# A change to a kernel

A Trainium2 kernel in raw Bass. Each change is traced through the code before it is run; then its result is given, and at the end why.

## The inputs

From the reference program:

~~~python
D_MODEL = 1024
BATCH = 1
SEQ = 128
DEPTH = 2
DEC_BATCH = 1
DEC_SEQ = 512
PAST_LEN = 128
GRID_W = 64
N_MOD = 6
EPS = 1e-6
N_HEADS = 8
N_KV_HEADS = 2
HEAD_DIM = 64
ATTN_W = N_HEADS * HEAD_DIM
KV_W = N_KV_HEADS * HEAD_DIM
Q_BLOCK = 128
ROPE_THETA = 10000.0
HY_CH = 256
HY_GROUPS = 4
HY_SHORT = 3
HY_BANDS = 16
HY_EMB = 1 + 2 * HY_BANDS
HY_FFN = 64
HY_FILTER_STD = 0.01
HY_DECAY_MIN = 3.07
HY_DECAY_MAX = 15.35
SG_W = 256
SG_GROUPS = 4
SG_GROUP_W = SG_W // SG_GROUPS
CHUNK = 128
MIX_W = ATTN_W + HY_CH + SG_W
Q_END = ATTN_W
K_END = Q_END + KV_W
V_END = K_END + KV_W
HY_END = V_END + 3 * HY_CH
IN_W = HY_END + 2 * SG_W
PEER_HEADS = 8
N_KEYS = 128
N_EXPERTS = N_KEYS * N_KEYS
PEER_KEY_DIM = 128
PEER_HALF = PEER_KEY_DIM // 2
PEER_TOPK = 16
TOKEN_BLOCK = 128
kernel_name = 'hyena_gmlp_gqa_peer_prefix_dit_step'
F32 = jnp.float32
~~~

The reference program's inputs, by name, type and shape:

~~~text
x_prompt: float32 [1, 128, 1024]
x_sample: float32 [1, 512, 1024]
cache_k: float32 [1, 2, 128, 2, 64]
cache_v: float32 [1, 2, 128, 2, 64]
c: float32 [1, 1024]
c_ctx: float32 [1024]
norm_mix_g: float32 [2, 1024]
norm_ffn_g: float32 [2, 1024]
ada_w: float32 [2, 1024, 6144]
ada_b: float32 [2, 6144]
w_in: float32 [2, 1024, 2048]
w_out: float32 [2, 1024, 1024]
q_norm_g: float32 [2, 64]
k_norm_g: float32 [2, 64]
hy_conv_w: float32 [2, 3, 768]
hy_conv_b: float32 [2, 768]
hy_fw1: float32 [2, 33, 64]
hy_fb1: float32 [2, 64]
hy_freq1: float32 [2, 64]
hy_fw2: float32 [2, 64, 64]
hy_fb2: float32 [2, 64]
hy_freq2: float32 [2, 64]
hy_fw3: float32 [2, 64, 512]
hy_decay: float32 [2, 2, 256]
hy_skip: float32 [2, 256]
sg_norm_g: float32 [2, 256]
sg_w: float32 [2, 4, 128, 128]
sg_b: float32 [2, 4, 128]
peer_wq: float32 [2, 1024, 1024]
peer_keys: float32 [2, 8, 2, 128, 64]
peer_u: float32 [2, 16384, 1024]
peer_v: float32 [2, 16384, 1024]
~~~

## The kernel

This version passes the check below. Parts that the changes do not touch are left out, as marked.

~~~python
from contextlib import ExitStack
import numpy as np
import concourse.bass as bass
from concourse import mybir
F32 = mybir.dt.float32
U32 = mybir.dt.uint32
ALU = mybir.AluOpType
ACT = mybir.ActivationFunctionType
AX = mybir.AxisListType
P = 128
D_MODEL = 1024
DEPTH = 2
LAT = 512
CTX = 128
TOK = LAT + CTX
# ... lines 16 to 24 left out
SG_W = 256
PEER_HEADS = 8
N_KEYS = 128
TOPK = 16
N_EXPERTS = N_KEYS * N_KEYS
KC = D_MODEL // P
TILES = TOK // P
LAT_TILES = LAT // P
N_MOD_BLOCKS = 6 * D_MODEL // 512
BLOCK = 2048
SLOTS = 4
ROWS = 4
IDX_PLACES = 4
L_, C_ = 0, 1
WIDTH = (LAT, CTX)
COLS = (slice(0, LAT), slice(LAT, TOK))
NT = (LAT_TILES, 1)
# ... lines 42 to 61 left out
ATT_UNITS = tuple(8 * n for n in NT)
def attention_jobs(l, st):
    n_units = ATT_UNITS[st]
    jobs = [("fence", l, st, 0), ("as", l, st, 0), ("as", l, st, 1)]
    for n in range(n_units):
# ... lines 67 to 72 stand in the diff
        for word in text.split():
            kind, n = word.split(":")
            out.append((kind, l, st, int(n)))
        return out
    if st == C_:
        jobs = js("mod:0 mod:1 modT:0 mod:2 modT:1 mod:3 modT:2 mod:4 modT:3 rms:0 mod:5 modT:4 f1:0 mod:6 modT:5 f2:0 "
                  "mod:7 modT:6 f3:4 mod:8 modT:7 hf:4 mod:9 modT:8 mod:10 modT:9 mod:11 modT:10 modT:11")
        jobs += js("qk:0 vt:4 hs:0 hy:0 ko:0 hy:1 hy:2 hy:3 hy:4 hy:5 su:0 ut:0 su:1 qk:1 sp:0 hs:1 qk:2 hs:2 qk:3 sp:1 "
                   "hs:3 qk:4 df:4 hs:4 cv:0 cv:1")
    else:
        jobs = js("rms:0 f1:0 f2:0 f3:0 f3:1 f3:2 f3:3 hf:0 hf:1 hf:2 hf:3 "
                  "qk:0 vt:0 hs:0 vt:1 vt:2 rot:0 vt:3 hy:0 ck:0 hy:1 hy:2 hy:3 hy:4 hy:5 su:0 ut:0 su:1 ut:1 "
                  "qk:1 sp:0 hs:1 qk:2 rot:1 hs:2 qk:3 rot:2 hs:3 qk:4 rot:3 hs:4 sp:1 df:0 rot:4 df:1 df:2 df:3 cv:0 cv:1")
    jobs += attention_jobs(l, st)
    jobs += [("wo", l, st, j) for j in range(KC)] + [("rms", l, st, 1)] + [("wq", l, st, j) for j in range(KC)]
# ... lines 88 to 97 stand in the diff
GROUP_TILE0 = tuple(u // PEER_HEADS for u in UNIT0)
PER_PIECE = 2
PIECES = TOPK // PER_PIECE
PICK_LINKS = (0, 5, 10, 16, 20, 23, 27)
PICK_PARTS = len(PICK_LINKS) - 1
def step_jobs(grp, u):
    n, jobs = UNITS[grp], []
    jobs += [("open", grp, u - 1, 0)] if u % PEER_HEADS == 1 else []
    jobs += [("stage", grp, u + 1, 0)] if u + 1 < n else []
    for p in range(PIECES):
        jobs += [("dot", grp, u, p)] if u < n else []
        jobs += [("add", grp, u - 1, p)] if u else []
        jobs += [("pick", grp, u + 1, p)] if u + 1 < n and p < PICK_PARTS else []
    jobs += [("weigh", grp, u, 0)] if u < n else []
    jobs += [("gexp", grp, u + 1, 0)] if u + 1 < n else []
    jobs += [("close", grp, u - 1, 0)] if u and u % PEER_HEADS == 0 else []
    return jobs
def expert_jobs(grp, steps):
    return [job for u in steps for job in step_jobs(grp, u)]
# ... lines 117 to 135 stand in the diff
    else:
        _a = 0
# ... lines 138 to 145 stand in the diff
NUMBER, _count = {}, {}
for _job in ORDER:
    NUMBER[_job] = _count.get(_job[0], 0)
    _count[_job[0]] = NUMBER[_job] + 1
def done(*job):
    return NUMBER[job] + 1
READ = {"rms": "stat_read", "mod": "modrow_ready", "modT": "mod_ready", "f1": "arg_ready", "f2": "arg_ready",
        "f3": "ab_ready", "hf": "filt_ready", "qk": "qg_ready", "vt": "vt_read", "hs": "hs_read", "rot": "rot_ready",
        "hy": "hy_read", "ck": "ck_ready", "ko": "ko_ready", "su": "su_ready", "ut": "ut_ready", "sp": "sp_ready",
        "df": "y_ready", "cv": "cv_ready", "wo": "x_ready", "wq": "pq_ready", "tok": "tok_ready", "ka": "key0_read",
        "kb": "key1_read"}
BANKED = [j for j in ORDER if j[0] in READ]
BANK = {j: 2 + i % 6 for i, j in enumerate(BANKED)}
BANK_BEFORE = {j: BANKED[i - 6] for i, j in enumerate(BANKED) if i >= 6}
def read_value(job):
    kind, l, st, n = job
    return 2 * NUMBER[job] + (1 if kind == "f1" else 2) if kind in ("f1", "f2") else NUMBER[job] + 1
STREAM = []
for _l in range(DEPTH):
    for _st in (C_, L_):
        def _b(kind, i, sem, *job):
            STREAM.append(((kind, _l, _st, i), (sem, done(job[0], _l, _st, job[1]))))
# ... lines 168 to 174 left out
        for _i, _sem, *_job in ((0, "vt_mm", "vt", _last), (1, "vt_mm", "vt", _last), (2, "hy_mm", "hy", 1),
# ... lines 176 to 189 left out
def mixer_peer_kernel(nc, xT_in, cT_in, cache_k, cache_v, ada, win, wout, wq, dft, dft_ctx, small, wide, decays,
                      fw12, featsT, sgw, keysT, rope, consts, peer_u, peer_v,
                      y_prompt, y_sample, new_k, new_v):
    with ExitStack() as ctx:
# ... lines 194 to 197 left out
        def grid(x, rows):
            return x.rearrange("p (a b) -> p a b", a=rows)
        ring = sb("ring", SLOTS * BLOCK)
        rows_ring = sb("rows_ring", 2 * ROWS * D_MODEL)
        xT = grid(sb("xT", KC * TOK)[:, :], KC)
        mix = grid(sb("mix", KC * TOK)[:, :], KC)
        hT, filt, gate_u, kT, qT, probs, probsT, scores, h_tok, raw, uT, x0, sin_arg, sin_out, filt_ab = ([] for _ in range(15))
        for st in (L_, C_):
# ... lines 206 to 210 left out
            at = [0]
# ... lines 212 to 252 left out
        sg_junk = sb("sg_junk", SG_W)
        sq = grid(sb("sq", 2 * LAT)[:, :], 2)
        ident = sb("ident", P)
        ones = sb("ones", P)
        head_ones = sb("head_ones", P)
        swap = sb("swap", P)
        tok_const = sb("tok_const", TILES + 1 + TOPK)
# ... lines 260 to 262 left out
        cos_sin = grid(sb("cos_sin", 2 * LAT)[:, :], 2)
        dft128 = grid(sb("dft128", 4 * P)[:, :], 4)
        csil = grid(sb("csil", 2 * KC)[:, :], KC)
# ... lines 266 to 277 left out
        rinv = small8[:, 20:22]
        topv = grid(sb("topv", 2 * TOPK)[:, :], 2)
        topi = grid(sb("topi", 2 * TOPK, U32)[:, :], 2)
        topf = grid(sb("topf", 2 * TOPK)[:, :], 2)
        best = sb("best", TOPK)
        pos = sb("pos", TOPK, U32)
        posij = grid(sb("posij", 2 * TOPK, U32)[:, :], 2)
        posf = grid(sb("posf", 2 * TOPK)[:, :], 2)
        picked = grid(sb("picked", 2 * TOPK)[:, :], 2)
        idxf = sb("idxf", TOPK)
        idx = [sb(f"idx{b}", TOPK, U32) for b in range(IDX_PLACES)]
        gate_e = sb("gate_e", TOPK)
        gate_s = sb("gate_s", 4)
        dots = sb("dots", TOPK)
        acts = sb("acts", TOPK)
        wts = sb("wts", TOPK)
        unit_cols = sb("unit_s", 2 * N_KEYS)
        unit_s = grid(unit_cols[:, :], 2)
# ... lines 296 to 301 stand in the diff
        acc8 = grid(psum_cols[:, 0:D_MODEL], KC)
        def slot(n):
# ... lines 304 to 310 stand in the diff
        qk_mm hsq_ready qg_ready hs_mm hs_read hr_ready qn_ready rot_mm rot_ready
        vt_mm vt_read sgr_ready sgn_ready su_mm su_ready sp_mm sp_ready
        hy_mm hy_read hy_conv gu_ready ut_mm ut_ready df_mm y_ready cv_mm cv_ready
        ck_mm ck_ready ko_mm ko_ready
        sc_mm max_ready exp_ready probs_ready pt_mm pt_ready pv_mm attn_ready
        wo_mm x_ready wq_mm pq_ready tok_mm tok_ready ka_mm kb_mm key0_read key1_read
# ... lines 317 to 321 left out
        landed = [sem(f"landed{k}") for k in range(SLOTS)]
        row_landed = [[sem(f"{name}_landed{k}") for k in range(ROWS)] for name in ("down", "up")]
        def qk_dst(st, n):
            if n:
                return qT[st][:, n - 1, :]
            return kT[L_][:, PAST:PAST + LAT] if st == L_ else kT[C_]
        def unit_of(st, n):
            c, half, t = n // (2 * NT[st]), n // NT[st] % 2, n % NT[st]
            return c, slice(64 * half, 64 * half + 64), t
        def att_bank(st, n):
            if st == C_:
                return psum_cols[:, 512 * (2 + n % 3):512 * (3 + n % 3)]
            return psum_cols[:, 1024 * (1 + n % 3):1024 * (2 + n % 3)]
        def out_bank(st, c):
            return psum[:, (0 if st == L_ else 6) + c % 2, :]
        def key_dst(st, i, half):
            return scores[st].rearrange("p (u h n) -> p u h n", h=2, n=N_KEYS)[:, 4 * i:4 * i + 4, half, :]
        KEYS = (PAST + LAT, CTX)
        HY_CHUNK = (2, 4, 3, 5, 0, 1)
# ... lines 341 to 348 stand in the diff
            return g - (GROUPS[grp][0] + 1) * PEER_HEADS
        def latent_tile(grp, tile):
            return tile - (GROUPS[grp][0] + 1)
        TOPK_LINKS = PICK_LINKS[-1]
        STEPS_BEFORE_PLAIN = (10, *range(16, TOPK_LINKS + 1))
# ... lines 354 to 363 stand in the diff
                    sp.wait_ge(s["cv_ready"], done("cv", l - 1, L_, 1))
                for dst, src in ((par[:], small[l]), (widep[:], wide[l]), (decay, decays[l]),
                                 (fw12_place, fw12[l][:, 0:2 * HY_FFN]), (fw3, fw12[l][:, 2 * HY_FFN:]), (sgwT, sgw[l]),
                                 (feats[C_], featsT[:, LAT:TOK]), (feats[L_], featsT[:, 0:LAT])):
                    sp.dma_start(dst, src).then_inc(s["small_loaded"], 16)
# ... lines 369 to 376 stand in the diff
                if kind == "keys":
                    sp.dma_start(slot(n)[:, 0:PEER_HEADS * N_KEYS], keysT[l]).then_inc(landed[n % SLOTS], 16)
                else:
                    src = dft[i] if kind in ("dft", "dftu") else {"ada": ada, "win": win, "wout": wout, "wq": wq}[kind][l][i]
                    sp.dma_start(slot(n), src).then_inc(landed[n % SLOTS], 16)
                if (kind, st, i) == ("wout", C_, 3):
                    sp.wait_ge(s["ko_ready"], l + 1)
                    sp.dma_start(new_k[l], k_out[:]).then_inc(s["cache_stored"], 16)
                    sp.wait_ge(s["vt_read"], done("vt", l, C_, LAT_TILES))
                    sp.dma_start(new_v[l], v_tok[:, LAT_TILES, :]).then_inc(s["cache_stored"], 16)
            sp.wait_ge(s["cache_stored"], 32 * DEPTH)
            for t in range(TILES):
                sp.wait_ge(s["y_copied"], t + 1)
                dst = y_sample[t * P:(t + 1) * P, :] if t < LAT_TILES else y_prompt
                sp.dma_start(dst, row(0, t % 2)).then_inc(y_stored[t % 2], 16)
            sp.wait_ge(y_stored[0], 16 * 3)
            sp.wait_ge(y_stored[1], 16 * 2)
        @block.gpsimd
        def _(pool):
            def fetch(table, grp, u, n, k):
                pool.wait_ge(s[("u_free", "v_free")[table]], (u + UNIT0[grp]) * TOPK + k + 1)
# ... lines 398 to 412 left out
            for grp in range(len(GROUPS)):
                step(grp, 0, 0)
                with pool.Fori(0, UNITS[grp] // IDX_PLACES - 1) as four:
                    for n in range(1, IDX_PLACES + 1):
                        step(grp, four * IDX_PLACES + n, n)
                for u in range(UNITS[grp] - IDX_PLACES + 1, UNITS[grp] + 1):
                    step(grp, u, u)
            for table in range(2):
                for k in range(ROWS):
                    pool.wait_ge(row_landed[table][k], 16 * (TOPK // ROWS) * sum(UNITS))
        def row_value(g, k):
            return g * (16 * (TOPK // ROWS)) + 16 * (k // ROWS + 1)
        @block.tensor
        def _(pe):
            def blk(kind, l, st, i):
                n = AT[kind, l, st, i]
                pe.wait_ge(landed[n % SLOTS], 16 * (n // SLOTS + 1))
# ... lines 430 to 435 stand in the diff
            def mod(l, st, n, g):
                for half in range(2):
                    w = blk("ada", l, st, 2 * n + half)
                    for j in range(4):
                        m = pe.matmul(g[0:2, 0:512], csil[:, 4 * half + j, :], w[:, j * 512:(j + 1) * 512],
                                      start=(half == 0 and j == 0), stop=(half == 1 and j == 3))
                m.then_inc(s["mod_mm"], 1)
            def modT(l, st, n, g):
                pe.wait_ge(s["modrow_ready"], done("mod", l, st, n))
                for j in range(4):
                    m = pe.transpose(g[:, 2 * j:2 * j + 2], mod_row[0:2, n % 2, j * P:(j + 1) * P], ident[0:2, 0:2])
                m.then_inc(s["modT_mm"], 1)
            def f1(l, st, n, g):
                pe.wait_ge(s["small_loaded"], 16 * 8 * (l + 1))
                pe.matmul(g[0:HY_FFN, 0:WIDTH[st]], fw1, feats[st], start=True, stop=True).then_inc(s["filt_mm"], 1)
            def f2(l, st, n, g):
                pe.wait_ge(s["sin_ready"], 2 * phase(l, st) + 1)
                pe.matmul(g[0:HY_FFN, 0:WIDTH[st]], fw2, sin_out[st][0:HY_FFN, 0, :], start=True, stop=True).then_inc(s["filt_mm"], 1)
            def f3(l, st, t, g):
                pe.wait_ge(s["sin_ready"], 2 * phase(l, st) + 2)
# ... lines 456 to 467 left out
            def hf(l, st, c, g):
                pe.wait_ge(s["ab_ready"], done("f3", l, st, TILE0[st] + NT[st] - 1))
                spectrum(l, st, c, g, lambda t, r: filt_ab[st][:, t, r, :], "dft").then_inc(s["hf_mm"], 1)
            def project(st, w, g, src, ready=None, first=0):
                for k in range(KC):
                    if ready:
                        pe.wait_ge(s[ready], first + k + 1)
# ... lines 475 to 482 left out
            def qk(l, st, n, g):
                w = half_of(blk("win", l, st, 0), 0) if n == 0 else half_of(blk("win", l, st, 6 + (n - 1) // 2), (n - 1) % 2)
                project(st, w, g, from_h(st), "h_ready", KC * NUMBER["rms", l, st, 0]).then_inc(s["qk_mm"], 1)
            def vt(l, st, t, g):
# ... lines 487 to 497 left out
            def hs(l, st, n, g):
                pe.wait_ge(s["hsq_ready"], done("qk", l, st, n))
                pe.matmul(g[:, 0:WIDTH[st]], head_ones[:], sq[:, n % 2, 0:WIDTH[st]], start=True, stop=True).then_inc(s["hs_mm"], 1)
            def rot(l, st, n, g):
                pe.wait_ge(s["qn_ready"], done("hs", l, st, n))
                pe.matmul(g, swap[:], qk_dst(st, n), start=True, stop=True).then_inc(s["rot_mm"], 1)
            def ck(l, st, n, g):
                pe.wait_ge(s["cache_loaded"], 32 * (l + 1))
                pe.transpose(g[:, 0:P], k_past[:], ident[:]).then_inc(s["ck_mm"], 1)
            def ko(l, st, n, g):
                pe.wait_ge(s["qn_ready"], done("hs", l, C_, 0))
                pe.transpose(g[:, 0:P], kT[C_], ident[:]).then_inc(s["ko_mm"], 1)
            def hy(l, st, i, g):
                project(st, half_of(blk("win", l, st, 2 + i // 2), i % 2), g, from_h(st)).then_inc(s["hy_mm"], 1)
            def su(l, st, j, g):
                project(st, half_of(blk("win", l, st, 5), j), g, from_h(st)).then_inc(s["su_mm"], 1)
            def ut(l, st, n, g):
                pe.wait_ge(s["gu_ready"], 2 * phase(l, st) + 2)
# ... lines 516 to 520 left out
            def sp_(l, st, j, g):
                pe.wait_ge(s["sgn_ready"], done("vt", l, st, TILE0[st] + NT[st] - 1))
# ... lines 523 to 528 left out
            def df(l, st, c, g):
                pe.wait_ge(s["ut_ready"], done("ut", l, st, NT[st] // 2 - 1 if st == L_ else 0))
                spectrum(l, st, c, g, lambda t, r: uT[st][:, t, :], "dftu").then_inc(s["df_mm"], 1)
            def cv(l, st, j, g):
                pe.wait_ge(s["y_ready"], done("df", l, st, TILE0[st] + NT[st] - 1))
# ... lines 534 to 543 left out
            def fence(l, st, n):
                if n == 0:
                    first = BANKED.index(("cv", l, st, 1)) + 1
                    for job in BANKED[first - 6:first]:
                        pe.wait_ge(s[READ[job[0]]], read_value(job))
                    if st == L_:
                        pe.wait_ge(s["rot_ready"], done("rot", l, st, 4))
                        pe.wait_ge(s["ck_ready"], l + 1)
                    else:
                        pe.wait_ge(s["qn_ready"], done("hs", l, st, 4))
                else:
                    pe.wait_ge(s["attn_ready"], 4 * phase(l, st) + 4)
                    pe.wait_ge(s["sp_ready"], done("sp", l, st, 1))
                    pe.wait_ge(s["cv_ready"], done("cv", l, st, 1))
            def att_scores(l, st, n):
                c, rows, t = unit_of(st, n)
                if n >= 3:
                    pe.wait_ge(s["pt_ready"], done("at", l, st, n - 3))
                g = att_bank(st, n)
                q = qT[st][rows, c, t * P:(t + 1) * P]
                if st == L_:
                    pe.matmul(g[:, 0:512], q, kT[st][rows, 0:512], start=True, stop=True)
                    m = pe.matmul(g[:, 512:TOK], q, kT[st][rows, 512:TOK], start=True, stop=True)
                else:
                    m = pe.matmul(g[:, 0:CTX], q, kT[st][rows, :], start=True, stop=True)
                m.then_inc(s["sc_mm"], 1)
# ... lines 570 to 576 stand in the diff
                pe.wait_ge(s["pt_ready"], done("at", l, st, n))
                if n % (2 * NT[st]) == 0 and c >= 2:
                    pe.wait_ge(s["attn_ready"], 4 * phase(l, st) + c - 1)
                blocks = [TILES, 0, 1, 2, 3] if st == L_ else [LAT_TILES]
                for i, b in enumerate(blocks):
                    m = pe.matmul(out_bank(st, c)[rows, t * P:(t + 1) * P], v_tok[:, b, rows], probsT[st][:, n % 2, i * P:(i + 1) * P],
                                  start=(i == 0), stop=(i == len(blocks) - 1))
                m.then_inc(s["pv_mm"], 1)
            def wo(l, st, j, g):
                project(st, half_of(blk("wout", l, st, j // 2), j % 2), g, from_mix(st)).then_inc(s["wo_mm"], 1)
            def wq_(l, st, j, g):
                project(st, half_of(blk("wq", l, st, j // 2), j % 2), g, from_h(st), "h_ready",
                        KC * NUMBER["rms", l, st, 1]).then_inc(s["wq_mm"], 1)
            def tok(l, st, i, g):
                t, half = i // 2, i % 2
                for k in range(4):
                    m = pe.transpose(g[:, k * P:(k + 1) * P], hT[st][:, 4 * half + k, t * P:(t + 1) * P], ident[:])
                m.then_inc(s["tok_mm"], 1)
            def key(l, st, i, g, half):
                t, h0 = i // 2, 4 * (i % 2)
                if i == 0 and half == 0:
                    pe.wait_ge(s["tok_ready"], done("tok", l, st, 2 * NT[st] - 1))
                    pe.wait_ge(s["pq_ready"], done("wq", l, st, KC - 1))
# ... lines 600 to 606 left out
            def open_tile(grp, tile):
                for b in range(2):
                    pe.matmul(acc[:, b, :], zeros[:], cos_sin[:, 0, :], start=True, stop=False)
            def add(grp, g, p):
                for k in range(PER_PIECE * p, PER_PIECE * (p + 1)):
                    pe.wait_ge(row_landed[1][k % ROWS], row_value(g, k))
                    pe.wait_ge(s["diag_ready"], latent_unit(grp, g) * TOPK + k + 1)
# ... lines 614 to 616 left out
            def close_tile(grp, tile):
                if GROUPS[grp][1] == L_:
                    for b in range(2):
                        m = pe.matmul(acc[:, b, :], zeros[:], cos_sin[:, 0, :], start=False, stop=True)
                    m.then_inc(s["acc_mm"], 1)
                    pe.wait_ge(s["acc_read"], latent_tile(grp, tile) + 1)
                else:
                    pe.wait_ge(s["v_free"], (tile + 1) * PEER_HEADS * TOPK + ROWS)
                for k in range(KC):
                    m = pe.transpose(acc[:, k // 4, k % 4 * P:k % 4 * P + P], out_chunk(GROUPS[grp][1], k), ident[:])
                m.then_inc(s["back_mm"], 1)
                pe.wait_ge(s["x_added"], tile + 1)
            mixers = {"rms": rms, "mod": mod, "modT": modT, "f1": f1, "f2": f2, "f3": f3, "hf": hf, "qk": qk, "vt": vt,
# ... lines 630 to 636 stand in the diff
                kind, a, b, n = job
                if kind in mixers:
                    before = BANK_BEFORE.get(job)
                    if before:
                        pe.wait_ge(s[READ[before[0]]], read_value(before))
                    mixers[kind](a, b, n, psum[:, BANK[job], :])
                elif kind in unbanked:
                    unbanked[kind](a, b, n)
                elif kind == "open":
                    if GROUPS[a][1] == L_:
                        open_tile(a, tile_of(a, b))
                elif kind == "add":
                    if GROUPS[a][1] == L_:
# ... lines 650 to 661 left out
            for t in range(TILES):
                if t >= 4:
                    pe.wait_ge(s["y_copied"], t - 3)
                for k in range(KC):
                    m = pe.transpose(psum[:, 2 * (t % 4) + k // 4, k % 4 * P:k % 4 * P + P], xT[:, k, t * P:(t + 1) * P], ident[:])
                m.then_inc(s["y_mm"], 1)
        @block.scalar
        def _(act):
            n_link = [0]
            def link(ins):
                n_link[0] += 1
                ins.then_inc(s["act_link"], 1)
                act.wait_ge(s["act_link"], n_link[0])
# ... lines 675 to 680 stand in the diff
                    if i:
                        act.wait_ge(s["x_ready"], done("wo", l, st, k))
                    if first + k >= 2:
                        act.wait_ge(s["sq_used"], first + k - 1)
                    act.activation(sq[:, k % 2, 0:w], xT[:, k, COLS[st]], ACT.Square).then_inc(s["sq_ready"], 1)
                act.wait_ge(s["sq_used"], first + KC)
# ... lines 687 to 691 left out
                for k in range(KC):
                    act.wait_ge(s["xn_ready"], first + k + 1)
                    act.activation(hT[st][:, k, :], hT[st][:, k, :], ACT.Identity, bias=modTs[l % 2][:, shift + k, st:st + 1],
                                   scale=modTs[l % 2][:, scale + k, st:st + 1]).then_inc(s["h_ready"], 1)
            def mod(l, st, n, g):
                q = NUMBER["mod", l, st, n]
# ... lines 698 to 701 left out
            def sine(l, st, i):
                act.wait_ge(s["arg_ready"], 2 * phase(l, st) + i + 1)
                act.activation(sin_out[st][0:HY_FFN, i, :], sin_arg[st][0:HY_FFN, 0, :], ACT.Sin).then_inc(s["sin_ready"], 1)
            def f3(l, st, t, g):
                q = NUMBER["f3", l, st, t]
                if st == C_:
                    act.wait_ge(s["small_loaded"], 16 * 8 * (l + 1))
# ... lines 709 to 712 left out
            def hf(l, st, c, g):
                act.wait_ge(s["hf_mm"], done("hf", l, st, c))
                act.copy(filt[st][:, c - TILE0[st], :, :].rearrange("p r n -> p (r n)"), g).then_inc(s["filt_ready"], 1)
            def qk(l, st, n, g):
                act.wait_ge(s["qk_mm"], done("qk", l, st, n))
                if n >= 2:
                    act.wait_ge(s["hs_mm"], done("hs", l, st, n - 2))
                act.activation(sq[:, n % 2, 0:WIDTH[st]], g[:, 0:WIDTH[st]], ACT.Square).then_inc(s["hsq_ready"], 1)
            def hs(l, st, n, g):
                w = WIDTH[st]
                act.wait_ge(s["hs_mm"], done("hs", l, st, n))
                if n >= 2:
                    act.wait_ge(s["qn_ready"], done("hs", l, st, n - 2))
                act.activation(tmp[:, n % 2, 0:w], g[:, 0:w], ACT.Ln, bias=eps).then_inc(s["hs_read"], 1)
                act.wait_ge(s["hs_read"], done("hs", l, st, n))
                act.activation(tmp[:, n % 2, 0:w], tmp[:, n % 2, 0:w], ACT.Exp, scale=-0.5).then_inc(s["hr_ready"], 1)
            def vt(l, st, t, g):
                act.wait_ge(s["vt_mm"], done("vt", l, st, t))
                if st == C_ and l:
                    act.wait_ge(s["cache_stored"], 32 * l)
                act.copy(v_tok[:, t, :], g[:, 0:P])
                act.activation(sg_v[:, t, :], g[:, P:P + SG_W], ACT.Gelu_apprx_tanh).then_inc(s["vt_read"], 1)
                if t == TILE0[st] + NT[st] - 1:
                    act.wait_ge(s["vt_read"], done("vt", l, st, t))
# ... lines 737 to 741 left out
            def ko(l, st, n, g):
                act.wait_ge(s["ko_mm"], l + 1)
                act.copy(k_out[:], g[:, 0:P]).then_inc(s["ko_ready"], 1)
            def hy(l, st, i, g):
                ph, w = phase(l, st), WIDTH[st]
                act.wait_ge(s["hy_mm"], done("hy", l, st, i))
# ... lines 748 to 757 left out
            def su(l, st, j, g):
                act.wait_ge(s["su_mm"], done("su", l, st, j))
                act.activation(mix[:, 6 + j, COLS[st]], g[:, 0:WIDTH[st]], ACT.Gelu_apprx_tanh).then_inc(s["su_ready"], 1)
            def ut(l, st, n, g):
                act.wait_ge(s["ut_mm"], done("ut", l, st, n))
                act.wait_ge(s["hy_conv"], 6 * phase(l, st) + 6)
                k = min(2, NT[st])
                act.copy(uT[st][:, 2 * n:2 * n + k, :].rearrange("p t n -> p (t n)"), g[:, 0:k * HY_CH]).then_inc(s["ut_ready"], 1)
            def wq_(l, st, j, g):
                act.wait_ge(s["wq_mm"], done("wq", l, st, j))
                act.copy(mix[:, j, COLS[st]], g[:, 0:WIDTH[st]]).then_inc(s["pq_ready"], 1)
            def ka(l, st, i, g):
                act.wait_ge(s["ka_mm"], done("ka", l, st, i))
                act.copy(key_dst(st, i, 0), grid(g, 4)).then_inc(s["key0_read"], 1)
            jobs = {"rms": rms, "mod": mod, "f1": lambda l, st, n, g: sine(l, st, 0), "f2": lambda l, st, n, g: sine(l, st, 1),
                    "f3": f3, "hf": hf, "qk": qk, "hs": hs, "vt": vt, "ko": ko, "hy": hy, "su": su, "ut": ut, "wq": wq_, "ka": ka}
            def att_exp(l, st, n):
                act.wait_ge(s["max_ready"], done("as", l, st, n))
                act.activation(probs[st][:, n % 2, :], att_bank(st, n)[:, 0:KEYS[st]], ACT.Exp, bias=negmax[:, n % 2:n % 2 + 1],
                               accum_out=rowsum[:, n % 2:n % 2 + 1]).then_inc(s["exp_ready"], 1)
            def att_copy(l, st, n):
                act.wait_ge(s["pt_mm"], done("at", l, st, n))
                if n >= 2:
                    act.wait_ge(s["pv_mm"], done("av", l, st, n - 2))
# ... lines 782 to 790 stand in the diff
            def gexp(grp, u):
                act.wait_ge(s["best_ready"], u + UNIT0[grp] + 1)
                if not isinstance(u, int) or UNIT0[grp] + u:
                    act.wait_ge(s["w_ready"], u + UNIT0[grp])
                act.activation(gate_e[:], best[:], ACT.Exp, bias=gate_s[:, 1:2], accum_out=gate_s[:, 0:1]).then_inc(s["gexp_ready"], 1)
            def weigh(g):
                act.wait_ge(s["u_free"], g * TOPK + ROWS + TOPK)
                act.activation(acts[:], dots[:], ACT.Gelu_apprx_tanh).then_inc(s["gelu_ready"], 1)
            def add(grp, g, p):
                if p == 0:
                    act.wait_ge(s["w_ready"], g + 1)
                for k in range(PER_PIECE * p, PER_PIECE * (p + 1)):
                    act.wait_ge(s["v_free"], g * TOPK + ROWS + k - 3)
                    act.activation(diag[:, k % 4, :], ident[:], ACT.Copy, scale=wts[:, k:k + 1]).then_inc(s["diag_ready"], 1)
# ... lines 805 to 811 stand in the diff
                if kind in jobs:
                    jobs[kind](a, b, n, psum[:, BANK[job], :])
                elif kind == "as":
                    if n < 2:
                        att_exp(a, b, n)
                elif kind == "at":
# ... lines 818 to 820 left out
                elif kind == "stage":
                    stage(a, b)
                elif kind == "gexp":
                    gexp(a, b)
                elif kind == "weigh":
                    weigh(UNIT0[a] + b)
                elif kind == "add":
                    if GROUPS[a][1] == L_:
                        add(a, UNIT0[a] + b, n)
                elif kind == "close":
                    if GROUPS[a][1] == L_:
                        close_tile(a, tile_of(a, b))
                elif kind == LOOP:
                    with act.Fori(b, n) as t:
                        for kind, u, m, p in loop_steps(a, t):
                            if kind == "stage":
                                stage(a, u)
                            elif kind == "gexp":
                                gexp(a, u)
# ... lines 840 to 845 left out
            for t in range(TILES):
# ... lines 847 to 850 left out
        @block.vector
        def _(dve):
            n_link = [0]
            def link(ins):
                n_link[0] += 1
# ... lines 856 to 861 stand in the diff
            def modT_(l, st, n, g):
                m = modTs[l % 2]
                if n == 0:
                    dve.wait_ge(s["small_loaded"], 16 * 8 * (l + 1))
                dve.wait_ge(s["modT_mm"], done("modT", l, st, n))
# ... lines 867 to 869 left out
                dve.wait_ge(s["mod_ready"], done("modT", l, st, n))
                if n in (3, 9):
                    sc, gain = (SC_M, S_GMIX) if n == 3 else (SC_F, S_GFFN)
                    for one in range(2):
                        ins = dve.scalar_tensor_tensor(out=m[:, sc:sc + KC, one], in0=m[:, sc:sc + KC, one], scalar=1.0,
                                                       in1=par[:, gain:gain + KC], op0=ALU.add, op1=ALU.mult)
# ... lines 876 to 878 left out
            def sine_arg(l, st, i, g):
                ph = phase(l, st)
# ... lines 881 to 891 left out
            def f3(l, st, t, g):
# ... lines 893 to 903 left out
            def qk(l, st, n, g):
                dve.wait_ge(s["hsq_ready"], done("qk", l, st, n))
                col = S_KG if n == 0 else S_QG
                dve.tensor_scalar(qk_dst(st, n), g[:, 0:WIDTH[st]], par[:, col:col + 1], 1.0 if n == 0 else HEAD_DIM ** -0.5,
                                  ALU.mult, ALU.mult).then_inc(s["qg_ready"], 1)
            def hs(l, st, n, g):
                dve.wait_ge(s["hr_ready"], done("hs", l, st, n))
                dve.wait_ge(s["qg_ready"], done("qk", l, st, n))
                dve.tensor_tensor(qk_dst(st, n), qk_dst(st, n), tmp[:, n % 2, 0:WIDTH[st]], ALU.mult).then_inc(s["qn_ready"], 1)
            def rot(l, st, n, g):
# ... lines 914 to 917 left out
                if n == 4:
                    dve.wait_ge(s["y_ready"], done("df", l, st, 0))
# ... lines 920 to 922 left out
            def vt(l, st, t, g):
                if t == TILE0[st] + NT[st] - 1:
                    dve.wait_ge(s["sgr_ready"], phase(l, st) + 1)
                    for i in range(TILE0[st], TILE0[st] + NT[st]):
                        dve.scalar_tensor_tensor(out=sg_v[:, i, :], in0=sg_v[:, i, :], scalar=sg_rstd[:, i:i + 1],
                                                 in1=sg_gain, op0=ALU.mult, op1=ALU.mult).then_inc(s["sgn_ready"], 1)
            def ck(l, st, n, g):
                dve.wait_ge(s["ck_mm"], l + 1)
                dve.tensor_copy(kT[L_][:, 0:PAST], g[:, 0:P]).then_inc(s["ck_ready"], 1)
            def hy(l, st, i, g):
# ... lines 933 to 939 left out
                dve.wait_ge(s["hy_read"], done("hy", l, st, i))
                cc, dst = HY_CHUNK[i], hy_dst(st, i)
# ... lines 942 to 945 left out
                if i in (1, 3):
                    dve.wait_ge(s["hy_conv"], 6 * ph + i + 1)
                    dve.tensor_tensor(dst, dst, x1[:, 0:w], ALU.mult).then_inc(s["gu_ready"], 1)
            def sp_(l, st, j, g):
                q, w, nt = NUMBER["sp", l, st, j], WIDTH[st], NT[st]
                dve.wait_ge(s["sp_mm"], q + 1)
                dve.wait_ge(s["su_ready"], done("su", l, st, j))
                dve.wait_ge(s["gu_ready"], 2 * phase(l, st) + 2)
# ... lines 954 to 958 left out
                dve.tensor_tensor(x, x, x1[:, 0:w], ALU.mult).then_inc(s["sp_ready"], 1)
            def df(l, st, c, g):
                q = NUMBER["df", l, st, c]
                dve.wait_ge(s["df_mm"], q + 1)
                dve.wait_ge(s["filt_ready"], done("hf", l, st, c))
                dve.wait_ge(s["sp_ready"], done("sp", l, st, 1))
# ... lines 965 to 968 left out
                if st == L_:
                    dve.wait_ge(s["rot_ready"], done("rot", l, st, 3 if c == 0 else 4))
# ... lines 971 to 974 left out
            def cv(l, st, j, g):
# ... lines 976 to 979 left out
                link(dve.scalar_tensor_tensor(out=x1[:, 0:w], in0=gate_u[st][:, j, :], scalar=par[:, S_SKIP + j:S_SKIP + j + 1],
                                              in1=g[:, 0:w], op0=ALU.mult, op1=ALU.add))
                dve.tensor_tensor(mix[:, 4 + j, COLS[st]], x1[:, 0:w], x0[st][:, j, :], ALU.mult).then_inc(s["cv_ready"], 1)
            def wo(l, st, j, g):
                x = xT[:, j, COLS[st]]
                dve.wait_ge(s["wo_mm"], done("wo", l, st, j))
                dve.scalar_tensor_tensor(out=x, in0=g[:, 0:WIDTH[st]], scalar=modTs[l % 2][:, G_M + j, st:st + 1], in1=x,
                                         op0=ALU.mult, op1=ALU.add).then_inc(s["x_ready"], 1)
            def tok(l, st, i, g):
                dve.wait_ge(s["tok_mm"], done("tok", l, st, i))
                dve.tensor_copy(h_tok[st][:, i * 512:(i + 1) * 512], g).then_inc(s["tok_ready"], 1)
            def kb(l, st, i, g):
                dve.wait_ge(s["kb_mm"], done("kb", l, st, i))
                dve.tensor_copy(key_dst(st, i, 1), grid(g, 4)).then_inc(s["key1_read"], 1)
            jobs = {"rms": rms, "modT": modT_, "f1": lambda l, st, n, g: sine_arg(l, st, 0, g),
                    "f2": lambda l, st, n, g: sine_arg(l, st, 1, g), "f3": f3, "qk": qk, "hs": hs, "rot": rot, "vt": vt,
                    "ck": ck, "hy": hy, "sp": sp_, "df": df, "cv": cv, "wo": wo, "tok": tok, "kb": kb}
            def att_max(l, st, n):
                dve.wait_ge(s["sc_mm"], done("as", l, st, n))
                dve.tensor_reduce(negmax[:, n % 2:n % 2 + 1], att_bank(st, n)[:, 0:KEYS[st]], AX.X, ALU.max, negate=True
                                  ).then_inc(s["max_ready"], 1)
# ... lines 1001 to 1008 stand in the diff
                    dve.wait_ge(s["pv_mm"], done("av", l, st, n))
                    dve.tensor_copy(mix[:, c, COLS[st]], out_bank(st, c)[:, 0:WIDTH[st]]).then_inc(s["attn_ready"], 1)
            def top16(vals, idxs, src, step):
                step(dve.max(vals[:, 0:8], src))
                step(dve.max_index(idxs[:, 0:8], vals[:, 0:8], src))
                step(dve.match_replace(src, vals[:, 0:8], src, -3.0e38))
                step(dve.max(vals[:, 8:16], src))
                step(dve.max_index(idxs[:, 8:16], vals[:, 8:16], src))
            def pick(grp, u, to, part):
                count = [PICK_LINKS[part]]
                v = u + UNIT0[grp]
                looped = not isinstance(u, int)
# ... lines 1021 to 1026 left out
                square = [P, TOPK, TOPK]
# ... lines 1028 to 1033 left out
                elif part == 2:
# ... lines 1035 to 1039 left out
                    dve.tensor_scalar(gate_s[:, 1:2], best[:, 0:1], -1.0, None, ALU.mult).then_inc(s["best_ready"], 1)
# ... lines 1041 to 1056 left out
            def dot(grp, u, t, p):
                for k in range(PER_PIECE * p, PER_PIECE * (p + 1)):
                    dve.wait_ge(row_landed[0][k % ROWS], row_value(u + UNIT0[grp], k))
                    dve.scalar_tensor_tensor(out=row(0, k), in0=row(0, k), scalar=1.0,
                                             in1=h_tok[GROUPS[grp][1]][:, bass.ds(t * D_MODEL, D_MODEL)], op0=ALU.mult,
                                             op1=ALU.mult, accum_out=dots[:, k:k + 1]).then_inc(s["u_free"], 1)
            def add(g, u, p):
                for k in range(PER_PIECE * p, PER_PIECE * (p + 1)):
                    dve.wait_ge(row_landed[1][k % ROWS], row_value(g, k))
                    x = grid(row(1, k), KC)
                    if u == 0 and k == 0:
                        m = dve.tensor_scalar(out_tok[C_], x, wts[:, k:k + 1], None, ALU.mult)
                    else:
                        dve.wait_ge(s["v_free"], g * TOPK + k + ROWS)
                        m = dve.scalar_tensor_tensor(out=out_tok[C_], in0=x, scalar=wts[:, k:k + 1], in1=out_tok[C_],
                                                     op0=ALU.mult, op1=ALU.add)
                    m.then_inc(s["v_free"], 1)
            def weigh(grp, u):
# ... lines 1075 to 1079 left out
                dve.scalar_tensor_tensor(out=wts[:], in0=acts[:], scalar=gate_s[:, 2:3], in1=gate_e[:],
                                         op0=ALU.mult, op1=ALU.mult).then_inc(s["w_ready"], 1)
                dve.wait_ge(s["w_ready"], g + 1)
            def close_tile(grp, tile, t):
                l, st = GROUPS[grp]
                dve.wait_ge(s["back_mm"], tile + 1)
                for k in range(KC):
                    x = xT[:, k, bass.ds(t * P + COLS[st].start, P)]
                    m = dve.scalar_tensor_tensor(out=x, in0=acc8[:, k, :], scalar=modTs[l % 2][:, G_F + k, st:st + 1],
# ... lines 1089 to 1095 stand in the diff
                    jobs[kind](a, b, n, psum[:, BANK[job], :])
                elif kind == "as":
                    att_max(a, b, n)
                    if n:
                        att_norm(a, b, n - 1)
                elif kind == "at":
                    if n == ATT_UNITS[b] - 2:
                        att_norm(a, b, n + 1)
                elif kind == "av":
                    att_out(a, b, n)
                elif kind == "pick":
                    pick(a, b, b % IDX_PLACES, n)
                elif kind == "dot":
                    dot(a, b, b // PEER_HEADS, n)
                elif kind == "add":
                    if GROUPS[a][1] == C_:
# ... lines 1112 to 1139 left out
def _constants():
# ... lines 1141 to 1155 left out
    rope = np.stack([np.cos(ang), np.sin(ang)], 1).astype(f)
# ... lines 1157 to 1169 left out
    dft_ctx = np.stack([co, si, co.T / CTX, si.T / CTX], 1).astype(f)
    return c, rope, feats, dft, dft_ctx
def kernel(**inputs):
# ... lines 1173 to 1176 left out
    L = DEPTH
    consts, rope, feats, dft, dft_ctx = _constants()
# ... lines 1179 to 1202 left out
    ada = x["ada_w"].reshape(L, 2, 4, P, N_MOD_BLOCKS, 512).transpose(0, 4, 1, 3, 2, 5).reshape(L, 2 * N_MOD_BLOCKS, P, BLOCK)
# ... lines 1204 to 1226 left out
~~~

## The check

Each version is built for the chip and then run in the instruction-level simulator with its race detector on. The run must end, and the outputs must be finite and agree with the reference within bounds. A version can fail by a data race, a semaphore race, a deadlock, NaN or inf, wrong values, a read of memory that it has not written, or a refusal by the build. The simulator fills memory that was never written with NaN and refuses most reads of bytes that still belong to an earlier tile.

## Change 1, to the kernel above

~~~diff
--- before.py
+++ after.py
@@ -67,6 +67,8 @@
         jobs += [("as", l, st, n + 2)] if n + 2 < n_units else []
         jobs += [("at", l, st, n)] + ([("av", l, st, n - 1)] if n else [])
     return jobs + [("av", l, st, n_units - 1), ("fence", l, st, 1)]
+def phase(l, st):
+    return 2 * l + (st == L_)
 def mixer_jobs(l, st):
     def js(text):
         out = []
@@ -88,10 +90,11 @@
     jobs += [("tok", l, st, i) for i in range(2 * NT[st])]
     for i in range(2 * NT[st]):
         jobs += [("ka", l, st, i), ("kb", l, st, i)]
+        jobs += start_jobs(phase(l, st)) if i == 1 else []
     return jobs
-COST = {"mod": 7, "modT": 1, "rms": 8, "f1": 1, "f2": 1, "f3": 1, "hf": 4, "qk": 8, "vt": 5, "hs": 1, "rot": 1, "ck": 1,
-        "ko": 1, "hy": 8, "su": 8, "ut": 1, "sp": 2, "df": 4, "cv": 8, "as": 2, "at": 2, "av": 2, "wo": 8, "wq": 8, "tok": 1,
-        "ka": 1, "kb": 1, "fence": 0}
+ROOM = {"mod": 68, "modT": 8, "rms": 10, "f1": 0, "f2": 0, "f3": 5, "hf": 30, "qk": 60, "vt": 45, "hs": 3, "rot": 2, "ck": 2,
+        "ko": 2, "hy": 50, "su": 65, "ut": 8, "sp": 5, "df": 8, "cv": 55, "as": 6, "at": 6, "av": 6, "wo": 60, "wq": 68,
+        "tok": 5, "ka": 4, "kb": 1, "fence": 0, "stage": 0, "pick": 0, "gexp": 0}
 GROUPS = ((0, C_), (0, L_), (1, C_), (1, L_))
 UNITS = tuple(PEER_HEADS * NT[st] for _, st in GROUPS)
 UNIT0 = tuple(sum(UNITS[:i]) for i in range(len(GROUPS)))
@@ -117,19 +120,19 @@
 def start_jobs(grp):
     return [("stage", grp, 0, 0)] + [("pick", grp, 0, p) for p in range(PICK_PARTS)] + [("gexp", grp, 0, 0)]
 def weave(mixer, experts):
-    total, cost, taken, out = sum(COST[j[0]] for j in mixer), 0, 0, []
+    total, cost, taken, out = sum(ROOM[j[0]] for j in mixer), 0, 0, []
     for job in mixer:
         out.append(job)
-        cost += COST[job[0]]
+        cost += ROOM[job[0]]
         upto = min(len(experts), len(experts) * cost // total)
         out += experts[taken:upto]
         taken = upto
     return out + experts[taken:]
 LOOP = "loop"
-ORDER = mixer_jobs(0, C_) + start_jobs(0)
+ORDER = mixer_jobs(0, C_)
 for _l in range(DEPTH):
     _c, _g = 2 * _l, 2 * _l + 1
-    ORDER += weave(mixer_jobs(_l, L_), expert_jobs(_c, range(UNITS[_c] + 1))) + start_jobs(_g)
+    ORDER += weave(mixer_jobs(_l, L_), expert_jobs(_c, range(UNITS[_c] + 1)))
     if _l + 1 < DEPTH:
         _a = 2
         ORDER += weave(mixer_jobs(_l + 1, C_), expert_jobs(_g, range(PEER_HEADS * _a + 1)))
@@ -138,8 +141,6 @@
         ORDER += expert_jobs(_g, range(1))
     ORDER += [(LOOP, _g, _a, LAT_TILES - 1)]
     ORDER += expert_jobs(_g, range(PEER_HEADS * (LAT_TILES - 1) + 1, UNITS[_g] + 1))
-    if _l + 1 < DEPTH:
-        ORDER += start_jobs(_g + 1)
 def loop_steps(grp, t):
     for kind, _, u, n in expert_jobs(grp, range(PEER_HEADS + 1, 2 * PEER_HEADS + 1)):
         yield kind, (t - 1) * PEER_HEADS + u, u, n
@@ -296,6 +297,7 @@
         cand = sb("cand", TOPK * TOPK)
         onehot = sb("onehot", TOPK * TOPK)
         diag = grid(sb("diag", 4 * P)[:, :], 4)
+        softmax_diag = grid(sg_junk[:, :], 2)
         psum_cols = ctx.enter_context(nc.psum_tensor("psum", [P, 8 * 512], F32))
         psum = grid(psum_cols[:, :], 8)
         acc = psum[:, 0:2, :]
@@ -304,7 +306,7 @@
             return ring[:, (n % SLOTS) * BLOCK:(n % SLOTS + 1) * BLOCK]
         def row(table, k):
             return rows_ring[:, (table * ROWS + k % ROWS) * D_MODEL:(table * ROWS + k % ROWS + 1) * D_MODEL]
-        names = """const_loaded silu_ready zero_ready small_loaded cache_loaded cache_stored
+        names = """first_loaded const_loaded silu_ready zero_ready small_loaded cache_loaded cache_stored
         sq_ready sq_used stat_read rstd_ready xn_ready h_ready
         mod_mm modrow_ready modT_mm mod_ready scale_ready
         filt_mm f3_mm arg_ready sin_ready env_ready ab_ready hf_mm filt_ready
@@ -341,8 +343,6 @@
         def hy_dst(st, i):
             return (x1[:, 0:WIDTH[st]], gate_u[st][:, 0, :], x1[:, 0:WIDTH[st]], gate_u[st][:, 1, :],
                     x0[st][:, 0, :], x0[st][:, 1, :])[i]
-        def phase(l, st):
-            return 2 * l + (st == L_)
         def tile_of(grp, u):
             return GROUP_TILE0[grp] + u // PEER_HEADS
         def latent_unit(grp, g):
@@ -354,10 +354,12 @@
         block = ctx.enter_context(nc.Block())
         @block.sync
         def _(sp):
-            for dst, src in ((xT, xT_in), (csil, cT_in), (ident[:], consts[0]), (ones[:], consts[1]),
-                             (head_ones[:], consts[2]), (swap[:], consts[3]), (cos_sin, rope), (dft128, dft_ctx),
-                             (tok_const[:], consts[4][:, 0:TILES + 1 + TOPK])):
-                sp.dma_start(dst, src).then_inc(s["const_loaded"], 16)
+            for dst, src in ((csil, cT_in), (ident[:], consts[0])):
+                sp.dma_start(dst, src).then_inc(s["first_loaded"], 16)
+            def const_loads():
+                for dst, src in ((xT, xT_in), (ones[:], consts[1]), (head_ones[:], consts[2]), (swap[:], consts[3]),
+                                 (cos_sin, rope), (dft128, dft_ctx), (tok_const[:], consts[4][:, 0:TILES + 1 + TOPK])):
+                    sp.dma_start(dst, src).then_inc(s["const_loaded"], 16)
             def small_loads(l):
                 if l:
                     sp.wait_ge(s["kb_mm"], done("kb", l - 1, L_, 2 * LAT_TILES - 1))
@@ -369,8 +371,11 @@
                 sp.dma_start(k_past[:], cache_k[l]).then_inc(s["cache_loaded"], 16)
                 sp.dma_start(v_tok[:, TILES, :], cache_v[l]).then_inc(s["cache_loaded"], 16)
             for n, ((kind, l, st, i), _) in enumerate(STREAM):
-                if (kind, st, i) == ("ada", C_, 0):
+                if (kind, st, i) == ("ada", C_, 0) and l:
                     small_loads(l)
+                if n == SLOTS:
+                    small_loads(0)
+                    const_loads()
                 if n >= SLOTS:
                     name, value = STREAM[n - SLOTS][1]
                     sp.wait_ge(s[name], value)
@@ -430,6 +435,8 @@
                 return slot(n)
             def rms(l, st, i, g):
                 first, w = KC * NUMBER["rms", l, st, i], WIDTH[st]
+                if first == 0:
+                    pe.wait_ge(s["const_loaded"], 16 * 7)
                 for k in range(KC):
                     pe.wait_ge(s["sq_ready"], first + k + 1)
                     pe.matmul(g[:, 0:w], ones[:], sq[:, k % 2, 0:w], start=(k == 0), stop=(k == KC - 1)).then_inc(s["sq_used"], 1)
@@ -570,7 +577,8 @@
             def att_transpose(l, st, n):
                 pe.wait_ge(s["probs_ready"], done("at", l, st, n))
                 for b in range(KEYS[st] // P):
-                    m = pe.transpose(att_bank(st, n)[:, b * P:(b + 1) * P], probs[st][:, n % 2, b * P:(b + 1) * P], ident[:])
+                    m = pe.matmul(att_bank(st, n)[:, b * P:(b + 1) * P], probs[st][:, n % 2, b * P:(b + 1) * P],
+                                  softmax_diag[:, n % 2, :], start=True, stop=True)
                 m.then_inc(s["pt_mm"], 1)
             def att_values(l, st, n):
                 c, rows, t = unit_of(st, n)
@@ -630,7 +638,7 @@
                       "hs": hs, "rot": rot, "ck": ck, "ko": ko, "hy": hy, "su": su, "ut": ut, "sp": sp_, "df": df, "cv": cv,
                       "wo": wo, "wq": wq_, "tok": tok, "ka": lambda *a: key(*a, 0), "kb": lambda *a: key(*a, 1)}
             unbanked = {"fence": fence, "as": att_scores, "at": att_transpose, "av": att_values}
-            pe.wait_ge(s["const_loaded"], 144)
+            pe.wait_ge(s["first_loaded"], 32)
             pe.wait_ge(s["silu_ready"], 1)
             pe.wait_ge(s["zero_ready"], 1)
             for job in ORDER:
@@ -675,6 +683,8 @@
             def rms(l, st, i, g):
                 q, w = NUMBER["rms", l, st, i], WIDTH[st]
                 first = KC * q
+                if first == 0:
+                    act.wait_ge(s["const_loaded"], 16 * 7)
                 if i == 0 and l:
                     act.wait_ge(s["x_added"], GROUP_TILE0[phase(l - 1, st)] + NT[st])
                 for k in range(KC):
@@ -782,9 +792,10 @@
                 act.copy(probsT[st][:, n % 2, :], att_bank(st, n)[:, 0:KEYS[st]]).then_inc(s["pt_ready"], 1)
             def stage(grp, u):
                 l, st = GROUPS[grp]
-                if isinstance(u, int) and u == 0:
-                    act.wait_ge(s["key0_read"], done("ka", l, st, 2 * NT[st] - 1))
-                    act.wait_ge(s["key1_read"], done("kb", l, st, 2 * NT[st] - 1))
+                if isinstance(u, int) and u < 2:
+                    last = 1 if u == 0 else 2 * NT[st] - 1
+                    act.wait_ge(s["key0_read"], done("ka", l, st, last))
+                    act.wait_ge(s["key1_read"], done("kb", l, st, last))
                 if not isinstance(u, int) or UNIT0[grp] + u:
                     act.wait_ge(s["idx_ready"], u + UNIT0[grp])
                 act.copy(unit_cols[:, :], scores[st][:, bass.ds(u * 2 * N_KEYS, 2 * N_KEYS)]).then_inc(s["staged"], 1)
@@ -805,7 +816,7 @@
             def close_tile(grp, tile):
                 act.wait_ge(s["acc_mm"], latent_tile(grp, tile) + 1)
                 act.copy(out_tok[L_], acc).then_inc(s["acc_read"], 1)
-            act.wait_ge(s["const_loaded"], 144)
+            act.wait_ge(s["first_loaded"], 32)
             act.activation(csil, csil, ACT.Silu).then_inc(s["silu_ready"], 1)
             for job in ORDER:
                 kind, a, b, n = job
@@ -856,6 +867,8 @@
                 ins.then_inc(s["dve_link"], 1)
                 dve.wait_ge(s["dve_link"], n_link[0])
             def rms(l, st, i, g):
+                if NUMBER["rms", l, st, i] == 0:
+                    dve.wait_ge(s["const_loaded"], 16 * 7)
                 dve.wait_ge(s["rstd_ready"], done("rms", l, st, i))
                 for k in range(KC):
                     dve.tensor_tensor(hT[st][:, k, :], xT[:, k, COLS[st]], rstd[:, 0:WIDTH[st]], ALU.mult).then_inc(s["xn_ready"], 1)
@@ -1001,8 +1014,10 @@
             def att_norm(l, st, n):
                 dve.wait_ge(s["exp_ready"], done("as", l, st, n))
                 link(dve.reciprocal(rinv[:, n % 2:n % 2 + 1], rowsum[:, n % 2:n % 2 + 1]))
-                dve.tensor_scalar(probs[st][:, n % 2, :], probs[st][:, n % 2, :], rinv[:, n % 2:n % 2 + 1], None,
-                                  ALU.mult).then_inc(s["probs_ready"], 1)
+                if n >= 2:
+                    dve.wait_ge(s["pt_mm"], done("at", l, st, n - 2))
+                dve.tensor_scalar(softmax_diag[:, n % 2, :], ident[:], rinv[:, n % 2:n % 2 + 1], None, ALU.mult
+                                  ).then_inc(s["probs_ready"], 1)
             def att_out(l, st, n):
                 if (n + 1) % (2 * NT[st]) == 0:
                     c = n // (2 * NT[st])
@@ -1089,7 +1104,6 @@
                                                  in1=x, op0=ALU.mult, op1=ALU.add)
                 m.then_inc(s["x_added"], 1)
             dve.memset(zeros[:], 0.0).then_inc(s["zero_ready"], 1)
-            dve.wait_ge(s["const_loaded"], 144)
             for job in ORDER:
                 kind, a, b, n = job
                 if kind in jobs:
~~~

### Trace

1. The diff, hunk by hunk.
 - `phase` moves to module level with its body unchanged.
 - `mixer_jobs` appends `start_jobs(phase(l, st))` after `ka`/`kb` number 1.
 - `COST` becomes `ROOM`, with zero weights for stage, pick and gexp.
 - `weave` uses `ROOM`. `ORDER` loses `start_jobs(0)`, `start_jobs(_g)` and the trailing `start_jobs(_g + 1)`.
 - `softmax_diag` is a [P, 2, 128] view of `sg_junk` (256 columns).
 - `first_loaded` is a new semaphore for `csil` and `ident`. The other seven constants go to `const_loaded` (7 × 16 = 112).
 - `small_loads(0)` and `const_loads()` move to stream entry n = 4.
 - PE, ACT and DVE wait for `const_loaded` 112 in the first `rms`. PE and ACT start on `first_loaded` 32. DVE loses its initial wait.
 - `att_transpose` becomes a matmul of `probs` with `softmax_diag`.
 - `stage` waits for key 1 when u = 0, and for the last key when u = 1.
 - `att_norm` writes `softmax_diag` instead of rescaling `probs`, with a new `pt_mm` wait.

2. Constants. Do the sums match? `first_loaded` receives two loads, 32, and the waits ask for 32. `const_loaded` receives xT, ones, head_ones, swap, cos_sin, dft128 and tok_const, seven loads, 112, and the waits ask for `16 * 7`. Both waits ask for the full total, so no partial DMA completion can satisfy them. The semaphore meaning is sound.

3. Does the delayed `small_loads(0)` block the early work? The first four stream entries go out at once. At n = 4, `small_loads(0)` (no wait when l = 0, as far as its printed start shows) and `const_loads()` are issued before the wait on `STREAM[0]`. `mod:0` and `mod:1` on PE need `csil`, covered by `silu_ready`, and four ada blocks. `modT` on DVE waits for `small_loaded` 128, whose loads need nothing from DVE. No cycle arises here.

4. DVE reads `ident` in `att_norm` without waiting on `first_loaded`. What orders it? DVE waits for `modT_mm` in `modT_` before any attention; PE reached that increment after `pe.wait_ge(s["first_loaded"], 32)`. The load is ordered before the read through PE.

5. The attention matmul. The stationary operand `probs[st][:, n % 2, b*P:...]` is [128 queries, 128 keys] and the moving operand is [128, 128]. The product is `probs.T @ diag(1/rowsum)`, which is [keys, queries] with each query column scaled. That equals the former normalise-then-transpose. Both operands sit in SBUF and the output in PSUM; each piece is 128 fp32 columns, so for the latent stream b = 0..3 fill one bank and b = 4 starts the next. Each uses `start=True`; by the Trainium skill's page on PSUM this clears status bits of the bank but not data, and none of the pieces accumulates. Values are right.

6. Reuse of `softmax_diag`. Unit 0 writes half 0 and unit 1 half 1. Unit 2 writes half 0 after `dve.wait_ge(s["pt_mm"], done("at", l, st, 0))`. The last latent unit, 31, waits for unit 29. At the next phase, `att_out` on DVE has already waited for `pv_mm`, which PE increments after its reads of every diagonal. The writers of `sg_junk` itself are in left-out lines, so that alias is not settled here; nothing printed shows a conflict.

7. Now the order of jobs. Is `start_jobs(grp)` still placed after the previous group has been picked and weighed? For group 0 it sits at the end of `mixer_jobs(0, C_)`, as before. For group 1 it sits inside `weave(mixer_jobs(0, L_), expert_jobs(0, range(9)))`, with `ka`/`kb` 2..7 after it. The expert list has 17 + 26 + 5·25 + 17 + 9 = 194 jobs. `ROOM` over the latent mixer totals 2945, and 2915 has been spent at `kb` 1, so 194·2915//2945 = 192 jobs are out. What is left is the last `add` and `close`; the picks and the weigh of unit 7 precede. `stage(1, 0)` asks for `idx_ready` 8 and `gexp(1, 0)` for `w_ready` 8, both served by earlier jobs. That placement holds.

8. Group 2. `mixer_jobs(1, C_)` has 2·NT = 2 key pairs, so i = 1 is its last, and it appends `start_jobs(phase(1, C_))` = `start_jobs(2)`. This mixer is woven with `expert_jobs(1, range(17))`, and only after that come `(LOOP, 1, 2, 3)` and the tail `range(25, 33)` of group 1. The removed lines `if _l + 1 < DEPTH: ORDER += start_jobs(_g + 1)` put `start_jobs(2)` after that loop and tail. So `stage(2, 0)`, its picks and `gexp(2, 0)` now stand before group 1's loop.

9. What do those jobs wait for? UNITS are (8, 32, 8, 32), so UNIT0 is (0, 8, 40, 48). `stage(2, 0)` on ACT executes `act.wait_ge(s["idx_ready"], u + UNIT0[grp])`, that is 40. The increments of `idx_ready` are in left-out lines, so the printed semaphores are taken instead. `gexp(2, 0)` executes `act.wait_ge(s["best_ready"], 41)` and then `act.wait_ge(s["w_ready"], 40)`.

10. Can `w_ready` reach 40 there? It rises by 1 per `weigh` in DVE's `.then_inc(s["w_ready"], 1)`, and the next line `dve.wait_ge(s["w_ready"], g + 1)` confirms one per unit. Group 0 gives 8. In the weave, group 1 weighs at most units 0..16, giving at most 25. Fifteen more weighs lie in the loop and tail. Each needs ACT's `gelu` from `weigh(g)` and each later unit needs ACT's `stage` and `gexp`. ACT walks `ORDER` in sequence and is stopped at or before `gexp(2, 0)`, so it never issues them.

11. Could another engine supply them? The weigh on DVE uses `acts`, filled only by ACT's `Gelu_apprx_tanh`, and `unit_s` is filled only by ACT's `stage`. `best_ready` likewise: one per pick, at most 8 + 18 + 1 = 27 against 41. ACT waits for increments that need ACT's own later instructions. This is a closed cycle that no timing changes.

12. Group 3, inside `mixer_jobs(1, L_)` with the experts of group 2, repeats the shape of step 7 and would be fine. The program never gets that far.

13. Weighing. The constant split, the scaled-transpose matmul and the diagonal reuse hold on the printed lines. The early start of group 2 stops ACT on counts that only ACT's later work can produce, on every schedule. The forecast is a deadlock in layer 1's context phase, before group 1's loop.

Verdict before the run: it deadlocks (chance of passing: 3 in 100).

### Result

The version deadlocked.

~~~text
DeadlockException: Deadlock detected!
simulate(): machine quiescent with 24 timeline(s) still parked — deadlock:
  core 0 I-15445: parked on SemWait { wait: SyncWait { sync_type: semaphore, id: 176, ant_name: Some("idx_ready"), wait_mode: sem_ge_imm, wait_value: Some(40), wait_reg: None }, receive_overhead_ns: 8 }
  core 0 I-1813: parked on SemWait { wait: SyncWait { sync_type: semaphore, id: 179, ant_name: Some("u_free"), wait_mode: sem_ge_reg, wait_value: None, wait_reg: Some("Pool_tmp_1810") }, receive_overhead_ns: 8 }
  core 0 I-21561: parked on SemWait { wait: SyncWait { sync_type: semaphore, id: 175, ant_name: Some("staged"), wait_mode: sem_ge_imm, wait_value: Some(41), wait_reg: None }, receive_overhead_ns: 7 }
[cut]
~~~

## Trying a fix

Steps 8 to 11 found it: `stage(2, 0)` parks on `idx_ready` 40, UNIT0 of group 2, before group 1's loop. `staged` 41 is its missing increment; the list is cut. Only group 2's start must return behind group 1's tail; groups 0, 1 and 3 keep the early start.

~~~diff
--- before.py
+++ after.py
@@ -91,5 +91,5 @@
     for i in range(2 * NT[st]):
         jobs += [("ka", l, st, i), ("kb", l, st, i)]
-        jobs += start_jobs(phase(l, st)) if i == 1 else []
+        jobs += start_jobs(phase(l, st)) if i == 1 and not (l and st == C_) else []
     return jobs
 ROOM = {"mod": 68, "modT": 8, "rms": 10, "f1": 0, "f2": 0, "f3": 5, "hf": 30, "qk": 60, "vt": 45, "hs": 3, "rot": 2, "ck": 2,
@@ -142,4 +142,6 @@
     ORDER += [(LOOP, _g, _a, LAT_TILES - 1)]
     ORDER += expert_jobs(_g, range(PEER_HEADS * (LAT_TILES - 1) + 1, UNITS[_g] + 1))
+    if _l + 1 < DEPTH:
+        ORDER += start_jobs(_g + 1)
 def loop_steps(grp, t):
     for kind, _, u, n in expert_jobs(grp, range(PEER_HEADS + 1, 2 * PEER_HEADS + 1)):
~~~

Group 1's 32 units now precede `start_jobs(2)`, so its counts of 40 come from earlier jobs on every engine. Each group starts once, and group 3's start stands after 192 of group 2's 194 expert jobs, past its last weigh. The remaining risk is a fault in layer 1 that the deadlock hid, such as the `sg_junk` alias in left-out lines; the same code ran in layer 0 without a report, so a pass is likely. Chance of passing: 88 in 100.

The patched version passed the check.

The run confirms that with group 2's start behind group 1's tail no wait is left unmet; the patched version was not run on a chip. The patch cures the fault. It gives up the early start of group 2 alone; groups 1 and 3 keep theirs, and group 0's start stands where it stood before the change. The wait for `staged` 41 lacked more than the increment of `stage(2, 0)`: only 26 stage jobs come before that job, so the increments of group 1's units 18 to 31 were missing too. The run tested the two hunks together, and neither is proven alone. The `sg_junk` alias and the increments of `idx_ready` rest on left-out lines.

## Why change 1 failed

The tensor, scalar and vector engines each walk `ORDER` in sequence, so a wait for a running total can be met only if the increments it still needs do not depend on work that stands behind that wait on the waiting engine. Before the change, `ORDER += start_jobs(_g + 1)` stood after group 1's tail, so all of its units were picked and weighed first.

A chip would be harmed too, though it was not run: the code's own waits form the cycle, and the Trainium skill's page on debugging hangs counts an unsatisfiable set of semaphore waits among the causes of a hang.

The trace in hindsight. The forecast was right, and steps 8 to 11 decided it. The recounts hold: 2945, 2915, 194 and 192 in step 7; 25 weighs and 15 missing in step 10; 27 as an upper bound in step 11. Counted exactly, 26 picks come before group 2's start.

Step 9 left `idx_ready` open because its increments are in left-out lines. The message settles it: ACT stops in `stage(2, 0)`, before the `gexp` that step 10 used. Step 6 left the `sg_junk` alias open; the patched version keeps it and passes, which settles it for the simulator only. Step 12's group 3 placement stands in the patched version as well.

To carry over. When a change moves jobs earlier in an order that several engines walk in sequence, compare each running-total wait in those jobs with the count that can be reached without any work behind that wait, for each place they move to. A start that fits group 1 can still deadlock group 2.
